# A change to a kernel

A Trainium2 kernel in raw Bass. Each change is traced through the code before it is run; then its result is given, and at the end why.

## The inputs

From the reference program:

~~~python
D_MODEL = 1024
BATCH = 1
SEQ = 256
DEPTH = 2
CHUNK = 64
GDN_HEADS = 8
GDN_DK = 128
GDN_DV = 128
GDN_CONV = 4
GDN_QK = GDN_HEADS * GDN_DK
GDN_V = GDN_HEADS * GDN_DV
GDN_IN = 2 * GDN_QK + 2 * GDN_V + 2 * GDN_HEADS
GDN_DT_MIN = 1e-3
GDN_DT_MAX = 1e-1
S5_GROUP = 16
S5_GROUPS = D_MODEL // S5_GROUP
S5_STATE = 64
S5_DT_MIN = 1e-3
S5_DT_MAX = 1e-1
D_FF = 11 * D_MODEL // 4
N_EXPERTS = 8
TOP_K = 2
D_FF_EXPERT = D_FF // 2
N_EVEN = (DEPTH + 1) // 2
N_ODD = DEPTH // 2
ALPHA = (2 * DEPTH) ** 0.25
BETA_INIT = (8 * DEPTH) ** -0.25
LN_EPS = 1e-5
NORM_EPS = 1e-6
DEPTH_2 = 1
PLE_DIM = 256
CONV_WIDTH = D_MODEL // 2
CONV_HEADS = 8
CONV_K = 3
SGU_WIDTH = D_MODEL // 2
SGU_HEADS = 8
SGU_HEAD_DIM = SGU_WIDTH // SGU_HEADS
CHUNK_2 = 128
MIX_WIDTH = CONV_WIDTH + SGU_WIDTH
IN_PROJ_WIDTH = 3 * CONV_WIDTH + 2 * SGU_WIDTH
N_GROUPS = 4
EXPERTS_PER_GROUP = 8
TOP_K_INNER = 2
D_EXPERT = D_MODEL // 2
EPS = 1e-6
_drawn_inputs = setup_inputs
def setup_inputs(seed=0):
    out = dict(first_inputs(seed))
    for name, value in second_inputs(seed + 1).items():
        if name != "x":
            out[name + "_2"] = value
    return out
def setup_inputs(seed=0):
    import zlib
    import numpy as np
    out = dict(_drawn_inputs(seed))
    spreads = {}
    factors = {'gdn_norm_g': 2.873,
     's5_lam_re': 8.0,
     's5_b_re': 3.083,
     's5_c_re': 3.142,
     'moe_b_router': 8.0,
     'g_sgu_2': 3.185,
     'b_group_2': 6.615,
     'b_router_2': 3.582,
     'g_ple_2': 7.891}
    for name, (base, spread) in spreads.items():
        noise = np.random.default_rng([zlib.crc32(name.encode()), seed]).standard_normal(out[name].shape)
        drawn = base * np.exp(spread * noise) if base else spread * noise
        out[name] = jnp.asarray(drawn.astype(out[name].dtype))
    for name, factor in factors.items():
        out[name] = (out[name] * factor).astype(out[name].dtype)
    return out
~~~

## The kernel

This version passes the check below. Parts that the changes do not touch are left out, as marked.

~~~python
from contextlib import ExitStack
from typing import NamedTuple
import numpy as np
import concourse.bass as bass
from concourse import mybir
F32 = mybir.dt.float32
F32R = mybir.dt.float32r
I32 = mybir.dt.int32
U32 = mybir.dt.uint32
ALU = mybir.AluOpType
ACT = mybir.ActivationFunctionType
AX = mybir.AxisListType
P = 128
SEQ, D = 256, 1024
HALVES, DC = SEQ // P, D // P
HEADS, CHUNK = 8, 64
# ... lines 17 to 34 left out
UNIT = 4096
RING = 3
# ... lines 37 to 45 left out
        self.sem, self.n = sem, 0
# ... lines 47 to 50 left out
def program(nc, I, out, upto="all"):
    ctx = ExitStack()
    with ctx:
# ... lines 54 to 56 left out
        def sem(name):
            if name not in sems:
                sems[name] = ctx.enter_context(nc.semaphore(name))
            return sems[name]
        xres = sb("xres", [P, HALVES, D])
# ... lines 62 to 72 left out
        bank = [psum[:, i, :] for i in range(8)]
# ... lines 74 to 91 left out
        rstd = cs(HALVES, 1)
# ... lines 93 to 122 left out
        ring_r = sb("ring_r", [P, RING, UNIT], F32R)
        xT_r = sb("xT_r", [P, DC, SEQ], F32R)
# ... lines 125 to 143 left out
        ple_low = rounded("ple_low", 0, DC, SEQ)
# ... lines 145 to 169 left out
        x1_high = xT_r.rearrange("p k t -> p (k t)").rearrange("p (h d) -> p h d", h=HALVES)
# ... lines 171 to 182 left out
        def mm(o, lhsT, rhs, start=True, stop=True, **kw):
            return nc.tensor.matmul(o, lhsT, rhs, start=start, stop=stop, **kw)
        TSTAGE = {0: 0, 1: 1, 2: 2, 4: 3, 5: 4, 6: 5}
        D_S5IN, D_GLU, D_WIN2, D_WOUT2, D_PLE, D_END = 0, 8, 24, 44, 52, 60
        WOUT2_ORDER = ((0, 0), (0, 1), (1, 0), (1, 1), (0, 2), (0, 3), (1, 2), (1, 3))
        def dn_place(p):
# ... lines 189 to 194 left out
            if p < D_PLE:
                j, i = WOUT2_ORDER[p - D_WOUT2]
                return U_WOUT2 + j, i
            return U_PLE + 1 + (p - D_PLE) // 4, p % 4
        def dn_columns(p):
            return p < D_GLU or D_WIN2 <= p < D_WIN2 + 12
        def dn_piece(tile, p):
            u, i = dn_place(p)
            if p < D_GLU:
                return tile[:, u % RING, D * i:D * (i + 1)].rearrange("p (k n) -> p k n", k=DC)
            w = tile[:, u % RING, :].rearrange("p (k n) -> p k n", k=DC)
            return w[:, :, i * P:(i + 1) * P] if dn_columns(p) else w[:, 2 * i:2 * i + 2, :]
        def dn_buffer(p):
            t = s5_in_high if p < D_GLU else glu_high if p < D_WIN2 else mix_high if p < D_PLE else ple_high
            return t[:, p % 3, :].rearrange("p (k n) -> p k n", k=DC if dn_columns(p) else 2)
        def dn_high(act, p):
            if p < 3:
                act.wait_ge(sem(f"piece_loaded{p}"), 32)
            else:
                unit_ready(act, dn_place(p)[0])
            if p >= 3:
                act.wait_ge(sem("dense_used"), p - 2)
            act.activation(dn_buffer(p), dn_piece(ring, p), ACT.Copy).then_inc(sem("dense_high"), 1)
        def dn_low(v, p):
            v.wait_ge(sem("dense_high"), p + 1)
            v.tensor_tensor(dn_piece(ring_r, p), dn_piece(ring, p), dn_buffer(p).bitcast(F32), ALU.subtract)\
             .then_inc(sem("dense_low"), 1)
        def dn_columns_tensor(pe, p, o, xh, xlo):
            pe.wait_ge(sem("dense_low"), p + 1)
            wh_, wl_ = dn_buffer(p), dn_piece(ring_r, p)
            for k in range(DC):
                mm(o, wh_[:, k, :], xh[:, k, :], k == 0, False)
                mm(o, wl_[:, k, :], xh[:, k, :], False, False)
                ins = mm(o, wh_[:, k, :], xlo[:, k, :], False, k == DC - 1)
            ins.then_inc(sem("dense_used"), 1)
        def dn_rows_tensor(pe, p, o, xh, xlo):
            pe.wait_ge(sem("dense_low"), p + 1)
            i = dn_place(p)[1]
            wh_, wl_ = dn_buffer(p), dn_piece(ring_r, p)
            for h in range(HALVES):
                t = slice(h * P, (h + 1) * P)
                for k in range(2):
                    kk = 2 * i + k
                    mm(o[h], xh[:, kk, t], wh_[:, k, :], kk == 0, False)
                    mm(o[h], xlo[:, kk, t], wh_[:, k, :], False, False)
                    ins = mm(o[h], xh[:, kk, t], wl_[:, k, :], False, kk == DC - 1)
            ins.then_inc(sem("dense_used"), 1)
# ... lines 242 to 256 left out
            v.reciprocal(rtmp[:, h, :], rtmp[:, h, :]).then_inc(sem("var_inv"), 1)
        def rows_at(n):
            return 4 * ROWS_WRITTEN.index(n)
        def norm_half(v, n, y, xn, h):
            if n < 4:
                quarters = (slice(0, 512), slice(512, 1024))
                if h == 0:
                    v.wait_ge(sem("lnp_loaded"), 32 * (n + 1))
                for f in quarters:
                    ins = v.scalar_tensor_tensor(xn[:, h, f], y[:, h, f], mv[:, h, 0:1], lnp[:, 0, f], ALU.subtract, ALU.mult)
                dve_link(v, ins)
                v.wait_ge(sem("rstd_ready"), 2 * n + h + 1)
                for f in quarters:
                    v.scalar_tensor_tensor(xn[:, h, f], xn[:, h, f], rstd[:, h, :], lnp[:, 1, f], ALU.mult, ALU.add)\
                     .then_inc(sem("rows_normed"), 1)
                return
            v.wait_ge(sem("rstd_ready"), 2 * n + h + 1)
            if n < 7:
                v.tensor_scalar(xn[:, h, :], y[:, h, :], rstd[:, h, :], None, ALU.mult).then_inc(sem("rows_normed"), 2)
            else:
                v.scalar_tensor_tensor(xn[:, h, :], y[:, h, :], rstd[:, h, :], lnp[:, 0, :], ALU.mult, ALU.mult)\
                 .then_inc(sem("rows_normed"), 2)
        def norm_vector(v, n, y, xn):
            for h in range(HALVES):
                norm_half(v, n, y, xn, h)
            v.wait_ge(sem("rows_normed"), rows_at(n) + 4)
        def norm_scalar(act, n):
            for h in range(HALVES):
                norm_root(act, n, h)
        def norm_root(act, n, h):
            act.wait_ge(sem("var_inv"), 2 * n + h + 1)
            act.activation(rstd[:, h, :], rtmp[:, h, :], ACT.Sqrt).then_inc(sem("rstd_ready"), 1)
        def turn_bank(n, h, q):
            return bank[2 * h + q if n < 2 else 4 + 2 * h + q]
        def turn_half(pe, n, xn, h):
            for q in range(2):
                rows = max(m for m in ROWS_WRITTEN if m <= n)
                pe.wait_ge(sem("rows_normed"), rows_at(rows) + 2 * h + (q + 1 if rows < 4 else 2))
                for c in range(4):
                    ins = pe.transpose(turn_bank(n, h, q)[:, c * P:(c + 1) * P],
                                       xn[:, h, (4 * q + c) * P:(4 * q + c + 1) * P], ident)
                ins.then_inc(sem("turned"), 1)
        def turn_tensor(pe, n, xn):
            t = TSTAGE[n]
            for h in range(HALVES):
                if n > 0 or h > 0:
                    turn_half(pe, n, xn, h)
# ... lines 304 to 333 left out
        S = cw(HEADS, P)
# ... lines 335 to 383 left out
        def gd_low(v, s):
            v.wait_ge(sem("gdn_high"), 1 + s + 1)
            v.tensor_tensor(gd_piece(ring_r, s), gd_piece(ring, s), gd_buffer(s).bitcast(F32), ALU.subtract)\
# ... lines 387 to 407 left out
        def gdn_tensor(pe):
            for c in range(QKV):
# ... lines 410 to 412 left out
                wh_, wl_, o = gd_buffer(c), gd_piece(ring_r, c), bank[c % 4][:, 0:SEQ]
                for k in range(DC):
                    mm(o, wh_[:, k, :], gxh[:, k, :], k == 0, False)
                    mm(o, wl_[:, k, :], gxh[:, k, :], False, False)
                    ins = mm(o, wh_[:, k, :], gxl[:, k, :], False, k == DC - 1)
# ... lines 418 to 422 left out
            def z_piece(j, i):
                s = QKV + 4 * j + i
                gd_split(pe, s)
                wh_, wl_ = gd_buffer(s), gd_piece(ring_r, s)
                for h in range(HALVES):
                    o, t = bank[4 + 2 * j + h][:, :], slice(h * P, (h + 1) * P)
                    for k in range(2):
                        kk = 2 * i + k
                        mm(o, gxh[:, kk, t], wh_[:, k, :], kk == 0, False)
                        mm(o, gxl[:, kk, t], wh_[:, k, :], False, False)
                        ins = mm(o, gxh[:, kk, t], wl_[:, k, :], False, kk == DC - 1)
# ... lines 434 to 448 left out
            for G in range(NGRP):
# ... lines 450 to 463 left out
                for i in range(HD):
                    for c, r in enumerate(CH):
                        kk = kT[:, h0 + i, h * P + CHUNK * c:h * P + CHUNK * (c + 1)]
                        mm(bank_own(4 + G % 2)[r, i, :], kk, kk)
# ... lines 468 to 586 left out
            turn_half(pe, 0, xres, 0)
            projected(1, 1)
            awake(10, 4)
        def gdn_scalar(act):
# ... lines 591 to 595 left out
            for c in range(QKV + 3):
                if c < QKV:
                    act.wait_ge(sem("qkv_ps"), c + 1)
                    act.activation(qkvT[:, c, :], bank[c % 4][:, 0:SEQ], ACT.Copy, scale=conv_w[:, c, TAPS - 1:TAPS])\
# ... lines 600 to 609 left out
            act.activation(beta[:, :, :], ba[:, :, 0:HEADS], ACT.Exp, scale=-1.0).then_inc(sem("gates_act"), 1)
            act_link(act, act.activation(sp_a[:, :, :], sp_a[:, :, :], ACT.Exp, scale=-1.0))
# ... lines 612 to 630 left out
            def rows_scaled(G):
                h, h0 = G // 2, HD * (G % 2)
                act.wait_ge(sem("krows_ps"), G + 1)
                for dst, by in ((kd, kd_s), (kbg, kbg_s)):
                    for i in range(HD):
                        act.activation(dst[:, HD * G + i, :], bank[0][:, i * P:(i + 1) * P], ACT.Copy, scale=by[:, h, h0 + i:h0 + i + 1])
                act.wait_ge(sem("vrows_ps"), G + 1)
                for i in range(HD):
                    ins = act.activation(vb[:, HD * G + i, :], bank[1][:, i * P:(i + 1) * P], ACT.Copy, scale=beta[:, h, h0 + i:h0 + i + 1])
# ... lines 640 to 681 left out
            for h in range(HALVES):
                norm_root(act, 0, h)
                turn_half_evacuate(act, 0, None, xT_r, h)
        def gdn_vector(v):
# ... lines 686 to 853 left out
            def x_low(h):
                for q in range(2):
                    o = (slice(None), slice(4 * q, 4 * q + 4), slice(h * P, (h + 1) * P))
                    v.wait_ge(sem("xT_ready"), 2 * h + q + 1)
                    v.tensor_tensor(xl[o], bank3(2 * h + q), xT_r[o].bitcast(F32), ALU.subtract).then_inc(sem("xl_ready"), 1)
            for h in range(HALVES):
                for j in range(2):
# ... lines 861 to 863 left out
                    xs = xres[:, h, 512 * j:512 * j + 512]
                    ins = v.scalar_tensor_tensor(xs, xs, ALPHA, bank[4 + 2 * j + h][:, :], ALU.mult, ALU.add)
                    norm_stats(v, 0, xres, h, j, ins)
                norm_half(v, 0, xres, xres, h)
# ... lines 868 to 874 left out
        def load_norm(eng, n):
            eng.dma_start(lnp[:, 0, :], I["ln_rows"][n, 0]).then_inc(sem("lnp_loaded"), 16)
            eng.dma_start(lnp[:, 1, :], I["ln_rows"][n, 1]).then_inc(sem("lnp_loaded"), 16)
# ... lines 878 to 940 left out
        def ffn_tensor(pe):
            for s, (kind, b, c) in enumerate(FF_ORDER[:FF_LAST]):
                pe.wait_ge(sem("ffn_split"), s + 1)
                wh_, wl_ = ff_buffer(s), ff_piece(ring_r, s)
                f = ff_chunk(b, c)
                if kind == "d":
                    pe.wait_ge(sem("ffn_hid"), f + 1)
                    hh, hl = ff_hh[:, f % 3, :], ff_hl[:, f % 3, :]
                    for h in range(HALVES):
                        t = slice(h * P, (h + 1) * P)
                        for j in range(2):
                            n = slice(512 * j, 512 * j + 512)
                            o = bank[2 * h + j][:, :]
                            mm(o, hh[:, t], wh_[:, n], f == 0, False)
                            mm(o, hl[:, t], wh_[:, n], False, False)
                            ins = mm(o, hh[:, t], wl_[:, n], False, f == NCH - 1)
                else:
# ... lines 958 to 960 left out
                    for k in range(DC):
                        mm(o, wh_[:, k, :], xT_r[:, k, :], k == 0, False)
                        mm(o, wl_[:, k, :], xT_r[:, k, :], False, False)
                        ins = mm(o, wh_[:, k, :], xl[:, k, :], False, k == DC - 1)
                ins.then_inc(sem("ffn_used"), 1)
            for h in range(HALVES):
                t = slice(h * P, (h + 1) * P)
                for s in range(FF_LAST, FF_PIECES):
# ... lines 969 to 972 left out
                    wh_, wl_, hh, hl = ff_buffer(s), ff_piece(ring_r, s), ff_hh[:, f % 3, :], ff_hl[:, f % 3, :]
                    for j in range(2):
                        n = slice(512 * j, 512 * j + 512)
                        o = bank[2 * h + j][:, :]
                        mm(o, hh[:, t], wh_[:, n], False, False)
                        mm(o, hl[:, t], wh_[:, n], False, False)
                        ins = mm(o, hh[:, t], wl_[:, n], False, f == NCH - 1)
                ins.then_inc(sem("ffn_used"), 1)
        def ffn_scalar(act):
            for s in range(FF_PIECES + 5):
# ... lines 983 to 1004 left out
                for i, at_ in enumerate((26, 29, 33, 37)):
                    if at_ <= s < at_ + 2:
# ... lines 1007 to 1009 left out
                        for g2 in range(2):
                            act.activation(bt[:, :, plane, S5_STATE * g2:S5_STATE * (g2 + 1)], t[:, :, :], ACT.Copy,
                                           scale=half_mask[:, g2:g2 + 1]).then_inc(sem("s5_masked"), 1)
# ... lines 1013 to 1015 left out
                if s == 8:
                    act.wait_ge(sem("s5_args"), 2)
                    act.activation(sn, th, ACT.Sin).then_inc(sem("s5_polar"), 1)
                    act.activation(t0, th, ACT.Sin, scale=0.5).then_inc(sem("s5_polar"), 1)
            assert FF_PIECES % 3 == 0
            for p in range(3):
                dn_high(act, D_S5IN + p)
            norm_scalar(act, 1)
            turn_evacuate(act, 1, None, xT_r)
# ... lines 1025 to 1030 left out
        def ffn_vector(v):
            for s in range(FF_PIECES + 5):
# ... lines 1033 to 1037 left out
                if s < FF_PIECES:
                    v.wait_ge(sem("ffn_high"), s + 1)
                    v.tensor_tensor(ff_piece(ring_r, s), ff_piece(ring, s), ff_buffer(s).bitcast(F32), ALU.subtract)\
# ... lines 1041 to 1047 left out
            for p in range(2):
                dn_low(v, D_S5IN + p)
            for h in range(HALVES):
                v.wait_ge(sem("ffn_used"), FF_LAST + h + 1)
                for j in range(2):
                    xs = xres[:, h, 512 * j:512 * j + 512]
                    ins = v.scalar_tensor_tensor(xs, xs, ALPHA, bank[2 * h + j][:, :], ALU.mult, ALU.add)
                    norm_stats(v, 1, xres, h, j, ins)
            norm_vector(v, 1, xres, xres)
            for h in range(HALVES):
                for q in range(2):
                    o = (slice(None), slice(4 * q, 4 * q + 4), slice(h * P, (h + 1) * P))
                    v.wait_ge(sem("xT_ready"), 4 + 2 * h + q + 1)
                    v.tensor_tensor(s5_x_low[o], bank3(2 * h + q), xT_r[o].bitcast(F32), ALU.subtract)\
                     .then_inc(sem("xl_ready"), 1)
            dn_low(v, D_S5IN + 2)
# ... lines 1064 to 1226 left out
        def s5_tensor(pe):
            def projected(c):
                if c >= 2:
                    pe.wait_ge(sem("s5_u_done"), c - 1)
                dn_columns_tensor(pe, D_S5IN + c, bank[c % 2][:, 0:SEQ], xT_r, s5_x_low)
# ... lines 1232 to 1279 left out
            def turned(h, q):
                pe.wait_ge(sem("glu_summed"), 2 * q + h + 1)
                for c in range(4):
                    ins = pe.transpose(bank[2 * q + h][:, c * P:(c + 1) * P],
                                       xres[:, h, 512 * q + c * P:512 * q + (c + 1) * P], ident)
# ... lines 1285 to 1291 left out
            def last_rows(h):
                t = slice(h * P, (h + 1) * P)
                for i in range(1, 4):
                    p = D_GLU + 12 + i
                    if h == 0:
                        pe.wait_ge(sem("dense_low"), p + 1)
                    wh_, wl_ = dn_buffer(p), dn_piece(ring_r, p)
                    for k in range(2):
                        kk = 2 * i + k
                        mm(bank[6 + h][:, :], xT_r[:, kk, t], wh_[:, k, :], False, False)
                        mm(bank[6 + h][:, :], hid_low[:, kk, t], wh_[:, k, :], False, False)
                        ins = mm(bank[6 + h][:, :], xT_r[:, kk, t], wl_[:, k, :], False, kk == DC - 1)
                ins.then_inc(sem("dense_used"), 1 + h)
            pe.wait_ge(sem("s5_gelu"), 2 * DC)
            pe.wait_ge(sem("ln_scaled"), 2)
            for j in range(4):
                for i in range(4 if j < 3 else 1):
                    pe.wait_ge(sem("hid_split"), 2 * i + 2)
                    dn_rows_tensor(pe, D_GLU + 4 * j + i, (bank[2 * j][:, :], bank[2 * j + 1][:, :]), xT_r, hid_low)
# ... lines 1311 to 1321 left out
        def s5_scalar(act):
# ... lines 1323 to 1333 left out
            for c in range(DC):
# ... lines 1335 to 1341 left out
                if c + 3 < DC:
                    dn_high(act, D_S5IN + c + 3)
                act.wait_ge(sem("dense_used"), D_S5IN + c + 1)
                act.activation(uT[:, c, :], bank[c % 2][:, 0:SEQ], ACT.Copy).then_inc(sem("s5_u_done"), 1)
            for q in range(DC):
                if q == DC - 1:
                    act.wait_ge(sem("s5_in_ps"), DC)
                    for i in range(3):
                        dn_high(act, D_GLU + i)
# ... lines 1351 to 1354 left out
                act.activation(xT_r[:, q, :], y, ACT.Gelu).then_inc(sem("s5_gelu"), 1)
                act.activation(s5_hid[:, q, :], y, ACT.Gelu).then_inc(sem("s5_gelu"), 1)
            load_norm(act, 2)
            for p in range(D_GLU + 3, D_GLU + 8):
                dn_high(act, p)
            def gate(j, h):
                act.wait_ge(sem("dense_used"), D_GLU + (8, 14 + 2 * h)[j])
                if j > 0:
                    act.wait_ge(sem("glu_done"), h + 1)
                act.activation(glu_s[:, h, :], bank[4 * j + 2 + h][:, :], ACT.Sigmoid).then_inc(sem("glu_sig"), 1)
# ... lines 1365 to 1367 left out
            for p in range(D_GLU + 8, D_GLU + 11):
                dn_high(act, p)
            gate(0, 0)
            gate(0, 1)
            for p in range(D_GLU + 11, D_WIN2):
                dn_high(act, p)
            split_high(act, 0, 0)
            gate(1, 0)
            evacuated(0, 0)
            evacuated(1, 0)
            gate(1, 1)
            evacuated(0, 1)
            norm_root(act, 2, 0)
            evacuated(1, 1)
            norm_root(act, 2, 1)
# ... lines 1383 to 1395 left out
        def s5_vector(v):
# ... lines 1397 to 1430 left out
            dn_low(v, D_S5IN + 3)
# ... lines 1432 to 1435 left out
            for q in range(DC + 2):
                if q < DC:
                    turned_in(q)
                for c in (2 * q + 4, 2 * q + 5):
                    if c < DC:
                        dn_low(v, D_S5IN + c)
# ... lines 1442 to 1451 left out
            dn_low(v, D_GLU)
            v.tensor_scalar(sums_ln[:, 0, :], bank[0][:, 0:EXPERTS], -1.0, None, ALU.mult)
            v.tensor_tensor(sums_ln[:, 1, :], bank[0][:, EXPERTS:2 * EXPERTS], b_r1, ALU.add).then_inc(sem("ln_scaled"), 1)
            dn_low(v, D_GLU + 1)
            hid_split(v, DC - 1)
            for p in range(D_GLU + 2, D_GLU + 11):
                dn_low(v, p)
            def summed(j, h):
# ... lines 1460 to 1462 left out
                xs = xres[:, h, 512 * j:512 * j + 512]
                v.scalar_tensor_tensor(xs, xs, ALPHA, glu_t, ALU.mult, ALU.add).then_inc(sem("glu_summed"), 1)
            def moments(j, h):
                v.wait_ge(sem("glu_summed"), 2 * j + h + 1)
                ins = v.bn_stats(stats[:, h, j, :], xres[:, h, 512 * j:512 * j + 512])
                if j == 1:
                    row_moments(v, 2, h, ins)
            for h in range(HALVES):
                summed(0, h)
                moments(0, h)
                for p in ((D_GLU + 11, D_GLU + 12), (D_GLU + 13, D_GLU + 14, D_GLU + 15))[h]:
                    dn_low(v, p)
# ... lines 1475 to 1477 left out
            v.wait_ge(sem("lnp_loaded"), 32 * 3)
# ... lines 1479 to 1482 left out
        def centre(v, h, q):
            f = slice(512 * q, 512 * q + 512)
            ins = v.scalar_tensor_tensor(centred[:, h, f], xres[:, h, f], mv[:, h, 0:1], lnp[:, 0, f], ALU.subtract, ALU.mult)
            if q == 1:
                dve_link(v, ins)
        def scale_rows(v, h):
            v.wait_ge(sem("rstd_ready"), 2 * 2 + h + 1)
            for q in range(2):
                f = slice(512 * q, 512 * q + 512)
                v.scalar_tensor_tensor(xres[:, h, f], centred[:, h, f], rstd[:, h, :], lnp[:, 1, f], ALU.mult, ALU.add)\
                 .then_inc(sem("rows_normed"), 1)
        def hid_split(v, z):
            v.wait_ge(sem("s5_gelu"), 2 * z + 2)
            v.tensor_tensor(hid_low[:, z, :], s5_hid[:, z, :], xT_r[:, z, :].bitcast(F32), ALU.subtract)\
# ... lines 1497 to 1510 left out
        xn = ew(HALVES, D)
        emb = ew(HALVES, D)
# ... lines 1513 to 1634 left out
        def moe1_tensor(pe):
# ... lines 1636 to 1660 left out
            def up(e, name, o):
                n = FF_BLOCKS[int(name[1])] * P
                slots = slice(P * (e % 2), P * (e % 2) + P)
                for ab in range(2):
                    i = 2 * M1_STREAM.index(name) + ab
                    pe.wait_ge(sem("m1_split"), NH * e + i + 1)
                    for k in range(DC // 2):
                        kk = DC // 2 * ab + k
                        ins = three(o[:, 0:n], xeh[:, kk, slots], xel[:, kk, slots], half_home(e, i), slice(n * k, n * k + n),
                                    kk == 0, kk == DC - 1)
# ... lines 1671 to 1756 left out
        def moe1_scalar(act):
# ... lines 1758 to 1765 left out
            def outputs(e):
                if e < EXPERTS:
                    act.wait_ge(ped, M1_PE[e - 1, "d2b"])
                for i in range(2):
                    if e == EXPERTS:
                        act.wait_ge(ped, M1_PE[LAST_EXPERT, ("d2a", "d2b")[i]])
                    act.activation(OUT_HIGH[(e - 1) % 2][:, 512 * i:512 * i + 512], bank[4 + i][:, :], ACT.Copy,
                                   scale=gate_slot[:, (e - 1) % 2:(e - 1) % 2 + 1]).then_inc(step, 1)
# ... lines 1774 to 1786 left out
            for h in range(HALVES):
                act.wait_ge(sem("rows_normed"), rows_at(2) + 2 * h + 2)
                act.activation(x1_high[:, h, :], xres[:, h, :], ACT.Copy).then_inc(sem("rows_high"), 1)
# ... lines 1790 to 1836 left out
        def moe1_vector(v):
# ... lines 1838 to 1840 left out
            def low_rows(h):
                v.wait_ge(sem("rows_high"), h + 1)
                v.tensor_tensor(x1_low[:, h, :], xres[:, h, :], x1_high[:, h, :].bitcast(F32), ALU.subtract)\
# ... lines 1844 to 1848 left out
            for h in range(HALVES):
                v.wait_ge(sem("rstd_ready"), 2 * 2 + h + 1)
                ins = v.scalar_tensor_tensor(lgE[:, h, :], lg[:, h, 0:EXPERTS], rstd[:, h, :], sums_ln[:, 1, :], ALU.mult, ALU.add)
# ... lines 1852 to 1879 left out
            def combined(e, *parts):
                for i in parts:
                    v.wait_ge(ped, M1_PE[e, f"c{i}"])
                    xs = xres[:, i // 2, 512 * (i % 2):512 * (i % 2) + 512]
# ... lines 1884 to 1955 left out
        def residual_vector(v, n, alpha):
            for h in range(HALVES):
                for j in range(2):
                    f = slice(512 * j, 512 * j + 512)
                    ins = v.scalar_tensor_tensor(xres[:, h, f], xres[:, h, f], alpha, yacc[:, h, f], ALU.mult, ALU.add)
                    norm_stats(v, n, xres, h, j, ins)
# ... lines 1962 to 2130 left out
        def moe2_scalar(act):
            act.wait_ge(sem("logits_ps"), 2 * HALVES)
            for h in range(HALVES):
                act.wait_ge(sem("rstd_ready"), 2 * 5 + h + 1)
                act.activation(x6_high[:, h, :], xres[:, h, :], ACT.Copy, scale=rstd[:, h, :]).then_inc(sem("rows_high"), 1)
# ... lines 2136 to 2142 left out
            def gathered(g, i):
                act.wait_ge(ped, M2_PE[g, f"x{i}"])
                for c in range(2):
                    q = 2 * i + c
                    ins = act.activation(xe_packs[q // 4][:, q % 4, :], packs_bank(i, g < 0)[:, 2 * P * c:2 * P * (c + 1)], ACT.Copy,
                                         scale=g_cols[:, 1, q:q + 1])
                ins.then_inc(step, 1)
            def outputs(g):
# ... lines 2151 to 2153 left out
                for i in range(2):
                    if g == PACKS:
                        act.wait_ge(ped, M2_PE[LAST_PACK, ("d1", "d3")[i]])
                    act.activation(out_even[:, 0, 512 * i:512 * i + 512], bank[4 + i][:, :], ACT.Copy,
                                   scale=gate_slot[:, (g - 1) % 2:(g - 1) % 2 + 1]).then_inc(step, 1)
# ... lines 2159 to 2180 left out
        def moe2_vector(v):
            for h in range(HALVES):
                logits = bank[2 + h][:, 0:GROUPS2 + EXPERTS2]
                v.wait_ge(sem("logits_ps"), HALVES + h + 1)
                v.wait_ge(sem("rstd_ready"), 2 * 5 + h + 1)
                if h == 0:
                    v.memset(lgE[:, :, GROUPS2:8], -3.0e38)
                v.scalar_tensor_tensor(lgE[:, h, 0:GROUPS2], logits[:, 0:GROUPS2], rstd[:, h, :], b_r2[:, 0:GROUPS2],
                                       ALU.mult, ALU.add)
                ins = v.scalar_tensor_tensor(lg[:, h, 0:GROUPS2 + EXPERTS2], logits, rstd[:, h, :], b_r2, ALU.mult, ALU.add)
# ... lines 2191 to 2205 left out
            for h in range(HALVES):
                v.wait_ge(sem("rows_high"), HALVES + h + 1)
                v.scalar_tensor_tensor(x6_low[:, h, :], xres[:, h, :], rstd[:, h, :], x6_high[:, h, :].bitcast(F32),
# ... lines 2209 to 2227 left out
            def combined(g):
                for i in range(4) if g < PACKS else (0, 2, 1, 3):
                    v.wait_ge(ped, M2_PE[g, f"c{i}"])
                    xs = xres[:, i // 2, 512 * (i % 2):512 * (i % 2) + 512]
# ... lines 2232 to 2266 left out
        OVER_SUM = (xres, xres, xres)
# ... lines 2268 to 2343 left out
        def overflow_scalar(act, n):
            nb = len(OVER_BLOCKS[n])
            step = sem(f"over_step{n}")
            with act.If(over_flag(act, n) == 1):
                with act.Fori(0, OVER_EXPERTS[n]) as it:
                    over_wait(act, n, it, 2)
                    for c in range(DC):
# ... lines 2351 to 2353 left out
                        else:
                            act.activation(xeT[:, c, :], src, ACT.Copy, scale=g_cols[:, 1, c:c + 1])
# ... lines 2356 to 2366 left out
        def overflow_vector(v, n, flag=None):
            nb = len(OVER_BLOCKS[n])
            step = sem(f"over_step{n}")
            rank, gate = ((mask1, comb1), (mask2, comb2), (mask2, comb2))[n]
            with v.If((over_flag(v, n) if flag is None else flag) == 1):
                v.tensor_scalar(iota_over, iota, float(OVER_FIRST[n] + 1), None, ALU.add).then_inc(step, 1)
                with v.Fori(0, OVER_EXPERTS[n]) as it:
                    over_wait(v, n, it, 0)
                    for h in range(HALVES):
                        v.tensor_scalar(sel[:, h, :], iota_over, rank[:, h, it].unsqueeze(1), None, ALU.is_equal)
                    for h in range(HALVES):
                        ins = v.tensor_scalar(selg[:, h, :], iota_over, rank[:, h, it].unsqueeze(1), gate[:, h, it].unsqueeze(1),
                                              ALU.is_equal, ALU.mult)
                    ins.then_inc(step, 1)
                    for b, nch in enumerate(OVER_BLOCKS[n]):
                        over_wait(v, n, it, 5 + 6 * b)
                        v.tensor_tensor(e_hid[:, 0:nch * P], e_silu[0][:, 0:nch * P], bank[1][:, 0:nch * P], ALU.mult)\
                         .then_inc(step, 1)
                        over_wait(v, n, it, 7 + 6 * b)
                        v.tensor_copy(e_hidT[:, 0:nch, :], bank3(2)[:, 0:nch, :]).then_inc(step, 1)
                    over_wait(v, n, it, 5 + 6 * nb)
                    for i in range(4):
                        y = OVER_SUM[n][:, i // 2, 512 * (i % 2):512 * (i % 2) + 512]
                        ins = v.tensor_tensor(y, y, bank[i][:, :], ALU.add)
                    ins.then_inc(step, 1)
                over_wait(v, n, OVER_EXPERTS[n], 0)
                if n == 1:
                    overflow_vector(v, 2)
        mw = Carver(work, moe_end, WORK)
        NC2 = CW // P
        zT = mw(NC2, SEQ + CONV2_TAPS - 1)
        cT = mw(NC2, SEQ)
        ycT = mw(NC2, SEQ)
        ug = mw(HALVES, CW)
        vg = mw(HALVES, CW)
        wsT = mw(SGU_HEADS, P)
        g_sgu = mw(CW)
        r_diag = mw(HALVES, P)
        r_cols, r_cols2 = mw(SEQ), mw(SEQ)
        vst = mw(HALVES, 6)
        vmv = mw(HALVES, 2)
        vrs = mw(HALVES, 1)
        SD = CW // SGU_HEADS
        w_ple = work[:, X2_AT:X2_AT + 2 * D].rearrange("p (k n) -> p k n", k=2)
        pT = front[:, PT_AT:].rearrange("p (k t) -> p k t", k=2)
        ple_whole = work[:, 0:DC * SEQ].rearrange("p (k t) -> p k t", k=DC)
# ... lines 2413 to 2419 stand in the diff
            for h in range(HALVES):
                for q in range(2):
                    o = (slice(None), slice(4 * q, 4 * q + 4), slice(h * P, (h + 1) * P))
                    act.wait_ge(sem("xT_ready"), 4 * t + 2 * h + q + 1)
                    act.activation(xT_r[o], x2_whole[o], ACT.Copy).then_inc(sem("x_rounded"), 1)
        def x2_split(v, n, *halves):
            m = 0 if n == 4 else 1
            for h in halves or range(HALVES):
                for q in range(2):
                    o = (slice(None), slice(4 * q, 4 * q + 4), slice(h * P, (h + 1) * P))
                    v.wait_ge(sem("x_rounded"), 10 * m + 2 * h + q + 1)
                    v.tensor_tensor(x2_low[o], x2_whole[o], xT_r[o].bitcast(F32), ALU.subtract).then_inc(sem("x_split"), 1)
        def mix2_tensor(pe):
            pe.wait_ge(sem("x_split"), 4)
            for j in range(3):
                for c in range(NC2):
                    dn_columns_tensor(pe, D_WIN2 + NC2 * j + c, bank[2 * j + c // 2][:, SEQ * (c % 2):SEQ * (c % 2) + SEQ],
                                      xT_r, x2_low)
                if j == 0:
                    pe.wait_ge(sem("mix2_operand"), HALVES)
                    for h in range(HALVES):
                        ins = mm(bank[6][:, h * P:(h + 1) * P], ones, r_diag[:, h, :])
                    ins.then_inc(sem("side_ps"), 1)
            for j in range(2):
                if j == 1:
                    pe.wait_ge(sem("c_done"), NC2)
                o = tuple(bank[6 + h if j == 0 else h][:, :] for h in range(HALVES))
                if j == 0:
                    pe.wait_ge(sem("side_kept"), 2)
                for i in range(4):
                    dn_rows_tensor(pe, D_WIN2 + 12 + 4 * j + i, o, xT_r, x2_low)
            def mixed():
                pe.wait_ge(sem("z2_done"), NC2)
                pe.wait_ge(sem("mix2_operand"), HALVES + 1)
                for h in range(HALVES):
                    pe.wait_ge(sem("v_normed"), h + 1)
                    for e in range(SGU_HEADS):
                        ins = mm(bank[2 + h][:, SD * e:SD * (e + 1)], wsT[:, e, :], vg[:, h, SD * e:SD * (e + 1)])
                    ins.then_inc(sem("mixed_ps"), 1)
            def gates_turned():
                pe.wait_ge(sem("gelu2_done"), 2 * HALVES)
                for h in range(HALVES):
                    pe.wait_ge(sem("ysgu_done"), h + 1)
                    for c in range(NC2):
# ... lines 2464 to 2466 left out
            for p, (j, i) in enumerate(WOUT2_ORDER):
# ... lines 2468 to 2474 left out
                if p < 6:
                    dn_rows_tensor(pe, D_WOUT2 + p, (bank[4 + 2 * j][:, :], bank[5 + 2 * j][:, :]), y2_high, y2_low)
            def last_rows(h):
                t = slice(h * P, (h + 1) * P)
                for p in (6, 7):
                    if h == 0:
                        pe.wait_ge(sem("dense_low"), D_WOUT2 + p + 1)
                    wh_, wl_, i = dn_buffer(D_WOUT2 + p), dn_piece(ring_r, D_WOUT2 + p), WOUT2_ORDER[p][1]
                    for k in range(2):
                        kk = 2 * i + k
                        mm(bank[6 + h][:, :], y2_high[:, kk, t], wh_[:, k, :], False, False)
                        mm(bank[6 + h][:, :], y2_low[:, kk, t], wh_[:, k, :], False, False)
                        ins = mm(bank[6 + h][:, :], y2_high[:, kk, t], wl_[:, k, :], False, kk == DC - 1)
                ins.then_inc(sem("dense_used"), 1)
            def turned(h, q):
                pe.wait_ge(sem("rows_normed"), rows_at(5) + 2 * q + h + 1)
                for c in range(4):
                    ins = pe.transpose(bank[4 + 2 * q + h][:, c * P:(c + 1) * P],
                                       xres[:, h, 512 * q + c * P:512 * q + (c + 1) * P], ident)
# ... lines 2494 to 2516 left out
        def mix2_scalar(act):
            mix2_loads(act)
            for c in range(NC2):
                dn_high(act, D_WIN2 + 3 + c)
                if c == 0:
                    norm_scalar(act, 4)
                act.wait_ge(sem("dense_used"), D_WIN2 + 2 * (c // 2) + 2)
                act.activation(cT[:, c, :], bank[c // 2][:, SEQ * (c % 2):SEQ * (c % 2) + SEQ], ACT.Copy).then_inc(sem("c_done"), 1)
            for p in range(D_WIN2 + 7, D_WIN2 + 17):
                dn_high(act, p)
# ... lines 2527 to 2529 left out
            dn_high(act, D_WIN2 + 17)
            dn_high(act, D_WIN2 + 18)
            for j in range(2):
                for h in range(HALVES):
                    act.wait_ge(sem("dense_used"), D_WIN2 + 16 + 4 * j)
                    act.activation((ug, vg)[j][:, h, :], bank[6 + h if j == 0 else h][:, :], ACT.Gelu_apprx_tanh,
                                   scale=rstd[:, h, :]).then_inc(sem("gelu2_done"), 1)
                if j == 0:
                    for p in (D_WIN2 + 19, D_WOUT2, D_WOUT2 + 1):
                        dn_high(act, p)
# ... lines 2540 to 2542 left out
            for p in range(D_WOUT2 + 2, D_WOUT2 + 6):
                dn_high(act, p)
# ... lines 2545 to 2547 left out
            for p in range(D_WOUT2 + 6, D_PLE):
                dn_high(act, p)
            norm_scalar(act, 5)
        def mix2_vector(v):
            for h in range(HALVES):
                row_sums(v, 4, xres, h)
            dn_low(v, D_WIN2 + 3)
            for h in range(HALVES):
                v.wait_ge(sem("rstd_ready"), 2 * 4 + h + 1)
                v.tensor_scalar(r_diag[:, h, :], ident, rstd[:, h, :], None, ALU.mult).then_inc(sem("mix2_operand"), 1)
# ... lines 2558 to 2560 left out
            for p in range(D_WIN2 + 4, D_WIN2 + 8):
                dn_low(v, p)
# ... lines 2563 to 2566 left out
            for c in range(NC2):
                dn_low(v, D_WIN2 + 8 + c)
# ... lines 2569 to 2571 left out
                v.wait_ge(sem("dense_used"), D_WIN2 + NC2 + 2 * (c // 2) + 2)
# ... lines 2573 to 2575 left out
            for c in range(NC2):
                dn_low(v, D_WIN2 + 12 + c)
# ... lines 2578 to 2582 left out
                v.wait_ge(sem("dense_used"), D_WIN2 + 2 * NC2 + 2 * (c // 2) + 2)
                v.tensor_tensor(ycT[:, c, :], ycT[:, c, :], bank[4 + c // 2][:, SEQ * (c % 2):SEQ * (c % 2) + SEQ], ALU.mult)\
                 .then_inc(sem("conv2_done"), 1)
            dn_low(v, D_WIN2 + 16)
# ... lines 2587 to 2589 left out
            for p in (D_WIN2 + 17, D_WIN2 + 18, D_WIN2 + 19, D_WOUT2, D_WOUT2 + 1):
                dn_low(v, p)
# ... lines 2592 to 2601 left out
            dn_low(v, D_WOUT2 + 2)
            for h in range(HALVES):
# ... lines 2604 to 2606 left out
                v.tensor_tensor(vg[:, h, :], vg[:, h, :], ug[:, h, :], ALU.mult).then_inc(sem("ysgu_done"), 1)
            for p in range(D_WOUT2 + 3, D_WOUT2 + 6):
                dn_low(v, p)
# ... lines 2610 to 2613 left out
            for p in range(D_WOUT2 + 6, D_PLE):
                dn_low(v, p)
            def summed(h, j):
                v.wait_ge(sem("dense_used"), D_WOUT2 + 6 + (h + 1) * j)
                xs = xres[:, h, 512 * j:512 * j + 512]
                v.tensor_tensor(xs, xs, bank[4 + 2 * j + h][:, :], ALU.add).then_inc(sem("rows_normed"), 1)
            def moments(h, j):
                v.wait_ge(sem("rows_normed"), rows_at(5) + 2 * j + h + 1)
                return v.bn_stats(stats[:, h, j, :], xres[:, h, 512 * j:512 * j + 512])
# ... lines 2623 to 2630 left out
            summed(0, 1)
            row_moments(v, 5, 0, moments(0, 1))
            evacuated(0, 0)
            evacuated(1, 0)
            summed(1, 1)
            evacuated(0, 1)
            ins = moments(1, 1)
            evacuated(1, 1)
            row_moments(v, 5, 1, ins)
        def late_loads(act):
            act.dma_start(lnp[:, 0, :], I["g_final"]).then_inc(sem("lnp_loaded"), 16)
        def emb_tensor(pe, j, h):
            pe.wait_ge(sem("p_loaded"), 32)
            for k in range(2):
                ins = mm(bank[4 + h][:, :], pT[:, k, h * P:(h + 1) * P], w_ple[:, k, 512 * j:512 * j + 512], k == 0, k == 1)
            ins.then_inc(sem("side_ps"), 1)
        def emb_scalar(act, j, h):
            act.wait_ge(sem("side_ps"), 1 + 2 * j + h + 1)
            act.activation(emb[:, h, 512 * j:512 * j + 512], bank[4 + h][:, :], ACT.Copy).then_inc(sem("side_kept"), 1)
        QUARTERS = (0, 2, 1, 3)
        def quarter(t, i):
            return t[:, 4 * (i % 2):4 * (i % 2) + 4, P * (i // 2):P * (i // 2) + P]
        def sums_tensor(pe):
            for i in QUARTERS:
                pe.wait_ge(sem("m2_dve"), M2_DVE[PACKS, f"c{i}"])
                for c in range(4):
                    ins = pe.transpose(combine_bank(i)[:, c * P:(c + 1) * P],
                                       xres[:, i // 2, 512 * (i % 2) + c * P:512 * (i % 2) + (c + 1) * P], ident)
                ins.then_inc(sem("turned"), 1)
            awake(12, 0)
        def sums_evacuate(v):
            for m, i in enumerate(QUARTERS):
                v.wait_ge(sem("turned"), 4 * TSTAGE[6] + m + 1)
                v.tensor_tensor(quarter(ple_whole, i), combine_bank(i).rearrange("p (c t) -> p c t", c=4),
                                bc(g_cols[:, 2, 4 * (i % 2):4 * (i % 2) + 4], 2, P), ALU.mult).then_inc(sem("xT_ready"), 1)
        def sums_round(act):
            for m, i in enumerate(QUARTERS):
                act.wait_ge(sem("xT_ready"), 4 * TSTAGE[6] + m + 1)
                act.activation(quarter(xT_r, i), quarter(ple_whole, i), ACT.Copy).then_inc(sem("x_rounded"), 1)
        def sums_split(v):
            for m, i in enumerate(QUARTERS):
                v.wait_ge(sem("x_rounded"), 10 + m + 1)
                v.tensor_tensor(quarter(ple_low, i), quarter(ple_whole, i), quarter(xT_r, i).bitcast(F32), ALU.subtract)\
# ... lines 2674 to 2712 stand in the diff
        @block.sync
        def _(sp):
            sp.dma_start(xT[:, :, :], I["x_cols"]).then_inc(sem("first_loaded"), 16)
            def load(u, src, n=UNIT):
                sp.dma_start(slot(u)[:, 0:n], src).then_inc(sem(f"unit_loaded{u % RING}"), 16)
            def dense(u, first):
                load(u, I["w_dense"][DENSE_AT[first] + u - first])
            def released(u):
                if u < 0:
                    return
                if u < U_Z:
                    sp.wait_ge(sem("qkv_ps"), 4 * (u + 1))
                elif u < U_WOUT:
                    sp.wait_ge(sem("z_ps"), 2 * (u - U_Z + 1))
                elif u < U_FFN:
                    sp.wait_ge(sem("wout_ps"), 3 + u - U_WOUT)
                elif u < U_S5IN:
                    last = max(s for s in range(FF_PIECES) if ff_unit(s) == u)
                    sp.wait_ge(sem("ffn_used"), last + 1 if last < FF_LAST else FF_PIECES)
                elif u < U_GLU:
                    sp.wait_ge(sem("dense_used"), D_S5IN + 4 * (u - U_S5IN + 1))
                elif u < U_MOE1:
                    sp.wait_ge(sem("dense_used"), D_GLU + 4 * (u - U_GLU + 1))
                elif u < U_WIN2:
                    sp.wait_ge(sem("m1_split"), 2 * (u - U_MOE1 + 1))
                elif u < U_WOUT2:
                    sp.wait_ge(sem("dense_used"), D_WIN2 + 4 * (u - U_WIN2 + 1))
                elif u < U_MOE2:
                    sp.wait_ge(sem("dense_used"), D_WOUT2 + 6 + 2 * (u - U_WOUT2))
            def dense_phase(first, n):
                for u in range(first, first + n):
                    released(u - RING)
                    dense(u, first)
            for i in range(4):
                sp.dma_start(ring[:, 0, i * D:(i + 1) * D], I["w_dense"][DENSE_AT[U_QKV]][:, i * D:(i + 1) * D])\
                  .then_inc(sem(f"piece_loaded{i}" if i < 3 else "unit_loaded0"), 16)
            for u in range(1, RING):
                dense(u, U_QKV)
            for name, dst in (("w_ba", w_ba), ("a_log", a_log), ("dt_bias", dt_bias),
                              ("norm_g", norm_g), ("consts", consts[:, :, :]), ("early", early[:, :, :]), ("x_rows", xres[:, :, :]),
                              ("g_cols", g_cols), ("conv2_w", conv2_w), ("b_sp", b_sp), ("s5_d", s5_d)):
                sp.dma_start(dst, I[name]).then_inc(sem("small_loaded"), 16)
            load_norm(sp, 0)
# ... lines 2756 to 2775 left out
            if LAST >= 3:
# ... lines 2777 to 2783 left out
                for i in (1, 0):
                    sp.wait_ge(sem("ffn_used"), FF_PIECES - 2 - 2 * i)
                    sp.dma_start(lnp[:, i, :], I["ln_rows"][1, i]).then_inc(sem("lnp_loaded"), 16)
# ... lines 2787 to 2814 left out
            if LAST >= 6:
                sp.wait_ge(sem("dense_used"), D_WOUT2)
# ... lines 2817 to 2840 left out
            src = xn if LAST == 7 else xres
# ... lines 2842 to 2846 left out
        def _(pe):
            gdn_tensor(pe)
            turn_tensor(pe, 0, xres)
            phase_end(pe, 1)
            if LAST >= 2:
# ... lines 2852 to 2854 left out
                turn_tensor(pe, 1, xres)
            if LAST >= 3:
                s5_tensor(pe)
            if LAST >= 4:
# ... lines 2859 to 2861 left out
                turn_half(pe, 4, xres, 0)
                turn_half(pe, 4, xres, 1)
# ... lines 2864 to 2874 left out
        def _(act):
# ... lines 2876 to 2881 left out
            if LAST >= 4:
                moe1_scalar(act)
                overflow_scalar(act, 0)
                for p in range(D_WIN2, D_WIN2 + 3):
                    dn_high(act, p)
                norm_scalar(act, 3)
# ... lines 2888 to 2891 left out
            if LAST >= 6:
                moe2_scalar(act)
                overflow_scalar(act, 1)
                for p in range(D_PLE, D_PLE + 2):
                    dn_high(act, p)
                sums_round(act)
                dn_high(act, D_PLE + 2)
# ... lines 2899 to 2901 left out
        def _(v):
# ... lines 2903 to 2908 left out
            if LAST >= 4:
                flag = moe1_vector(v)
                overflow_vector(v, 0, flag)
                for h in range(HALVES):
                    row_sums(v, 3, xres, h)
                for h in range(HALVES):
                    norm_half(v, 3, xres, xres, h)
# ... lines 2916 to 2927 left out
        def _(g):
# ... lines 2929 to 2932 left out
            if LAST >= 4:
                for p in range(D_WIN2, D_WIN2 + 3):
                    dn_low(g, p)
                x2_split(g, 4, 0)
                phase_end(g, 4)
            if LAST >= 6:
                for p in range(D_PLE, D_PLE + 2):
                    dn_low(g, p)
# ... lines 2941 to 2945 left out
    I = {name: nc.dram_tensor(name, a.shape, F32, kind="ExternalInput").ap() for name, a in arrays.items()}
# ... lines 2947 to 3052 left out
~~~

## The check

Each version is built for the chip and then run in the instruction-level simulator with its race detector on. The run must end, and the outputs must be finite and agree with the reference within bounds. A version can fail by a data race, a semaphore race, a deadlock, NaN or inf, wrong values, a read of memory that it has not written, or a refusal by the build. The simulator fills memory that was never written with NaN and refuses most reads of bytes that still belong to an earlier tile.

## Change 1, to the kernel above

~~~diff
--- before.py
+++ after.py
@@ -2413,7 +2413,7 @@
         x2_whole = work[:, X2_AT:X2_AT + DC * SEQ].rearrange("p (k t) -> p k t", k=DC)
         assert X2_AT + 3 * DC * SEQ <= moe_end and s5_tmp_at == S5_TMP, (moe_end, s5_tmp_at)
         assert mw.at <= EXTRA_AT, mw.at
-        ple_g = ug.rearrange("p a b -> p (a b)")[:, 0:512]
+        ple_g = [ug[:, i, :] for i in range(2)]
         ple_t = vg.rearrange("p a b -> p (a b)")[:, 0:512]
         def x2_round(act, n):
             t = TSTAGE[n]
@@ -2674,39 +2674,60 @@
                  .then_inc(sem("x_split"), 1)
         def ple_tensor(pe):
             pe.wait_ge(sem("x_split"), 14)
-            for j in range(2):
-                for i in range(4):
-                    dn_rows_tensor(pe, D_PLE + 4 * j + i, (bank[4 + 2 * j][:, :], bank[5 + 2 * j][:, :]), xT_r, ple_low)
+            for p in range(5):
+                j = p // 4
+                dn_rows_tensor(pe, D_PLE + p, (bank[4 + 2 * j][:, :], bank[5 + 2 * j][:, :]), xT_r, ple_low)
+            for h in range(HALVES):
+                t = slice(h * P, (h + 1) * P)
+                for i in range(1, 4):
+                    p = D_PLE + 4 + i
+                    if h == 0:
+                        pe.wait_ge(sem("dense_low"), p + 1)
+                    wh_, wl_ = dn_buffer(p), dn_piece(ring_r, p)
+                    for k in range(2):
+                        kk = 2 * i + k
+                        mm(bank[6 + h][:, :], xT_r[:, kk, t], wh_[:, k, :], False, False)
+                        mm(bank[6 + h][:, :], ple_low[:, kk, t], wh_[:, k, :], False, False)
+                        ins = mm(bank[6 + h][:, :], xT_r[:, kk, t], wl_[:, k, :], False, kk == DC - 1)
+                ins.then_inc(sem("dense_used"), 1)
         def ple_scalar(act):
             late_loads(act)
             dn_high(act, D_PLE + 3)
             norm_scalar(act, 6)
-            for p in range(D_PLE + 4, D_END):
+            def gate(i):
+                act.wait_ge(sem("dense_used"), D_PLE + (4, 4, 6, 7)[i])
+                if i >= 2:
+                    act.wait_ge(sem("ple_done"), i - 1)
+                act.activation(ple_g[i % 2], bank[4 + i][:, :], ACT.Sigmoid, scale=rstd[:, i % 2, :]).then_inc(sem("ple_sig"), 1)
+            for p in range(D_PLE + 4, D_END - 1):
                 dn_high(act, p)
-            for i in range(4):
-                act.wait_ge(sem("dense_used"), D_PLE + 4 + 4 * (i // 2))
-                if i >= 1:
-                    act.wait_ge(sem("ple_done"), i)
-                act.activation(ple_g, bank[4 + i][:, :], ACT.Sigmoid, scale=rstd[:, i % 2, :]).then_inc(sem("ple_sig"), 1)
-            norm_scalar(act, 7)
+            gate(0)
+            gate(1)
+            dn_high(act, D_END - 1)
+            for h in range(HALVES):
+                gate(2 + h)
+                norm_root(act, 7, h)
         def ple_vector(v):
             v.wait_ge(sem("dense_low"), D_PLE + 2)
             dn_low(v, D_PLE + 2)
             for h in range(HALVES):
                 row_sums(v, 6, xres, h)
-            for p in range(D_PLE + 3, D_END):
+            for p in range(D_PLE + 3, D_END - 1):
                 dn_low(v, p)
             v.wait_ge(sem("side_kept"), 2 + 4)
             for i in range(4):
                 j, h = i // 2, i % 2
+                if i == 1:
+                    dn_low(v, D_END - 1)
                 v.wait_ge(sem("ple_sig"), i + 1)
-                ins = v.tensor_tensor(ple_t, ple_g, emb[:, h, 512 * j:512 * j + 512], ALU.mult)
+                ins = v.tensor_tensor(ple_t, ple_g[h], emb[:, h, 512 * j:512 * j + 512], ALU.mult)
                 ins.then_inc(sem("ple_done"), 1)
                 v.wait_ge(sem("ple_done"), i + 1)
                 xs = xres[:, h, 512 * j:512 * j + 512]
                 norm_stats(v, 7, xres, h, j, v.tensor_tensor(xs, xs, ple_t, ALU.add))
-            v.wait_ge(sem("lnp_loaded"), 32 * 4 + 16)
-            norm_vector(v, 7, xres, xn)
+                if j == 1:
+                    v.wait_ge(sem("lnp_loaded"), 32 * 4 + 16)
+                    norm_half(v, 7, xres, xn, h)
         LAST = {"gdn": 1, "ffn": 2, "s5": 3, "moe1": 4, "mix2": 5, "moe2": 6, "all": 7}[upto]
         STORES = HALVES
         block = ctx.enter_context(nc.Block())
~~~

### Trace

**Step 1: the hunks.**
- `ple_g`: was the first 512 columns of `ug`, now a list `ug[:, 0, :]`, `ug[:, 1, :]`.
- `ple_tensor`: five pieces go through `dn_rows_tensor`. Pieces 57 to 59 are then run with h outermost into banks 6 and 7, with one `dense_used` increment per half.
- `ple_scalar`: `gate(i)` with new `dense_used` and `ple_done` values; `dn_high` of 59 moves after two gates; `norm_root` is placed per half.
- `ple_vector`: `dn_low` of 59 moves into trip i == 1; `ple_g[h]`; `norm_half` in trips 2 and 3 instead of `norm_vector`.

**Step 2: shapes.** `CW` is the convolution width, 512 by `CONV_WIDTH`, which agrees with `NC2 = CW // P` and the two 256-column slices per bank. `ug[:, i, :]` is therefore [128, 512], equal to bank and `emb` slices. The ScalarE reads PSUM and writes SBUF at fp32. All operands are legal.

**Step 3: do the pieces and PSUM groups add up?** With D_PLE = 52, p = 52..55 has j = 0 and goes to banks 4 and 5. p = 56 has j = 1 and i = `dn_place(56)[1]` = 56 % 4 = 0, so kk = 0 and 1, and start is true at kk = 0 in banks 6 and 7. The later loop has i = 1, 2, 3, pieces 57, 58, 59, and kk = 2..7, all with start false. Stop comes at kk = 7. Each bank holds one group, cleared once. Both halves receive all eight k and all three products, so the sums are complete.

**Step 4: `dense_used` values.** Entry is 52 if earlier phases count one per piece. The mix2 tail gives 6 + 1 + 1, and the s5 tail gives 1 + 2 for its three pieces. The PLE phase then gives 53..57, 58 after h = 0 and 59 after h = 1.
- It ends at 59, not 60. Does a wait need 60? The printed waits in this phase are `D_PLE + (4, 4, 6, 7)[i]`, that is 56, 56, 58, 59, and `dn_high`'s p − 2, at most 57. All are reached. `released` in the printed branches asks for nothing of PLE. The lines left out of the sync block cannot be checked.

**Step 5: buffer reuse.** Pieces 57, 58, 59 use slots 0, 1, 2 of `ple_high`, and all three must stay live through h = 1. `dn_high(59)` writes slot 2, last used by piece 56, and waits for 57, which is piece 56's matmul increment. Piece 58 waits for 56, meaning piece 55 is done. No piece 60 exists to overwrite slot 0. In `ring_r` each of the four pieces has its own quarter of the unit, so the low halves stay too.

**Step 6: can the engines deadlock?**
- ScalarE: high 56, 57, 58 need `dense_used` 54, 55, 56. gate(0) and gate(1) need 56, and neither waits for VectorE. High 59 needs 57.
- VectorE: low 55..58, then `side_kept`, then trip 0 needs `ple_sig` 1 from gate(0). Trip 1 starts with `dn_low(59)`, needing `dense_high` 60, which follows gate(1) and `dense_used` 57. TensorE gives 57 from low 56, already issued.
- TensorE h = 0 waits for `dense_low` 58, 59, 60; the last comes from trip 1. Then 58 opens gate(2).
- gate(2) needs `ple_done` 1, from trip 0. Trip 2 uses `ple_sig` 3, takes stats, and `norm_root(7, 0)` waits for `var_inv` 15. VectorE then waits for `rstd_ready` 15, which that root gives.
- gate(3) needs 59 and `ple_done` 2; trip 3 follows, then `var_inv` 16 and `rstd_ready` 16.
No cycle appears. This takes `norm_stats` to run the row moments of its own h at j = 1. Its body is left out, but gdn's `norm_half` directly after each half's j loop needs that.

**Step 7: gate buffer races.** gate(2) overwrites `ple_g[0]`, read by trip 0's multiply. The `ple_done` wait for 1 is met only by that multiply, since the increments come in order from VectorE. gate(3) overwrites `ple_g[1]` after `ple_done` 2. gate(1) writes the other half, so it does not touch what trip 0 reads.

**Step 8: `rstd`.** `norm_root(7, 0)` rewrites `rstd[:, 0, :]` between gate(2) and gate(3). gate(3) scales by `rstd[:, 1, :]`, still the n = 6 value; it is replaced only by the root after it. gate(2)'s read of column 0 is finished before its `ple_sig`, which `var_inv` 15 depends on. No stale or torn scale results.

**Step 9: bank collisions.** gates 0 and 1 read banks 4 and 5 while TensorE writes 6 and 7. gate(2) reads bank 6 while h = 1 writes bank 7. The PSUM page of the Trainium skill states that different banks run clean. gate(3) follows the final matmul increment; TensorE matmuls complete in program order by the skill's tensor engine page.

**Step 10: the early `xn` write.** `norm_half(v, 7, xres, xn, 0)` now writes `xn[:, 0, :]` after `dense_used` 58, when TensorE may still read `xT_r`, `ple_low`, `ple_high` and `ring_r` for h = 1. Formerly gate 3 held it until every matmul had ended. Does `xn` share bytes with any of these? `xT_r` and `ring_r` are tensors of their own. `xn = ew(HALVES, D)` comes from a carver whose base is left out, and so is the body of `rounded("ple_low", 0, ...)`. An overlap would be a race, but the printed lines do not establish one. This stays the open risk. `emb[:, 1, 512:1024]`, read in trip 3, is a separate carving from `xn`.

**Step 11: the other new bytes.** `ug[:, 1, :]` is new in this phase. Its mix2 use ends when the `ysgu_done` multiply reads it, long before. `ple_t` lies in `vg`, disjoint. Whether an alias covers it lies in lines left out.

**Step 12: the removed wait and the final norm.** `norm_vector` ended in a VectorE wait for `rows_at(7) + 4`. `norm_half` still adds 2 per half to `rows_normed`, so the total is unchanged. The store runs on the sync queue, and its wait line is left out; VectorE's own wait never ordered that queue. The `lnp_loaded` wait for 144 now precedes each half's read of `lnp[:, 0, :]`. `norm_half` reads `xres[:, h, :]` after `rstd_ready`, which depends on stats over both adds.

**Step 13: weighing.** The counts, gates, roots, banks and buffer slots all close. The riskiest new access is the early write of `xn[:, 0, :]` beside the h = 1 matmuls. No printed line shows an overlap, and separate names and carvings speak for disjoint bytes, but nothing proves it. A data race there would be the leading failure. The forecast is a pass with that reserve.

Verdict before the run: it passes the check (chance of passing: 66 in 100).

### Result

The version failed with a data race.

~~~text
RaceCondition: Single-core race (core 0)
READ(sb_small) without proper synchronization with prior op WRITE(sb_small) which is Activation instruction #872, but this READ is only synchronized with Activation instructions through #871.
Prior Instruction I-12527 : ACT Activation wait:S[var_inv]>=13 out=[dt.float32@sb_small_set+28:[[56, 128], [1, 1]]] in=[dt.float32@sb_small_set+30:[[56, 128], [1, 1]], 0, 1, 0] func=ActivationFunctionType.Sqrt  update:S[rstd_ready]++1
Current Instruction I-12540 : ACT Activation wait:S[dense_used]>=56 out=[dt.float32@sb_work_set+12726:[[30208, 128], [1, 512]]] in=[dt.float32@psum_set+2048:[[4096, 128], [1, 512]], 0, dt.float32@sb_small_set+28:[[56, 128], [1, 1]], 0] func=ActivationFunctionType.Sigmoid  update:S[ple_sig]++1
~~~

## Trying a fix

The prior write, Activation #872 (`var_inv` >= 13), is `norm_root(act, 6, 0)`; the current read, waiting for `dense_used` 56, is `gate(0)` taking `rstd[:, 0, :]` as scale. Count 56 ends piece 55, whose low half needed `dn_high` of 55, issued just before that root: coverage through #871. Highs 56, 57 and 58 wait only for 54, 55 and 56. Before the change, `dn_high` of 59 also preceded the gates; its wait for 57 depends on `dn_high` of 56, issued after both roots. Moving it behind `gate(1)` removed that order. `gate(1)` has the same slip with `rstd[:, 1, :]`; gates 2 and 3 wait for 58 and 59. A repair must wait for both roots: `rstd_ready` 14, once, before `gate(0)`, leaving piece 59 late.

~~~diff
--- before.py
+++ after.py
@@ -2702,4 +2702,5 @@
             for p in range(D_PLE + 4, D_END - 1):
                 dn_high(act, p)
+            act.wait_ge(sem("rstd_ready"), 2 * 6 + HALVES)
             gate(0)
             gate(1)
~~~

Count 14 arrives only when both n = 6 roots have completed, so gates 0 and 1 read finished scales. Both roots stand earlier in the same queue and need only `var_inv` 13 and 14, so the wait adds no cycle; the increments to 15 and 16 come after it in program order. A second fault could still show: the early write of `xn[:, 0, :]` beside the h = 1 matmuls rests on carvings left out. That reserve remains, but a pass is likelier. Chance of passing: 77 in 100.

The patched version passed the check.

The message names only `gate(0)` and column 0, and the pass bears out that cause; that `gate(1)` lacked the same order follows from its wait for 56, not from a message. The patch orders both and keeps piece 59 late (not run on a chip). Count 14 makes `gate(0)` wait for the second root too, where 13 would do. "Highs 56, 57 and 58 wait only for 54, 55 and 56" omits `unit_ready(act, dn_place(p)[0])`, whose body is left out; by the message, no wait before `gate(0)` proved a ScalarE instruction past #871 complete. No race on the early `xn` write was raised; no further place shows the slip.

## Why change 1 failed

The rule comes from the message: ScalarE program order alone does not order a read after a write on that same engine. A wait for a semaphore value that descends from the producer itself, or from a compute instruction issued after it on that engine, does. Before the change, the wait for 57 gave both gates that cover.

The vector engine page of the Trainium skill measured a stale read where a ScalarE accumulator output is the next op's `scale`, and names one intervening DVE op among the remedies. Here a root and three copies intervene, so harm on a chip seems unlikely, by inference from that measurement (not run).

The trace in hindsight. Step 6 recorded "gate(0) and gate(1) need 56, and neither waits for VectorE" and tested this only for deadlock. Step 8 asked about `rstd`, but only whether `norm_root(7, ...)` overwrites it too early. Neither asked what proves an n = 6 root finished before its gate reads it; ScalarE issue order was silently taken as enough. Step 8's "No stale or torn scale results" was therefore unproven, and step 13's claim that gates and roots "all close" was false.

Step 5 even noted that piece 59 waits for 57, without noting that its move behind two gates drops this cover.

Step 10 left the early `xn` write as the open risk, and step 13 ranked it as the leading failure. The patched version keeps that write, and the check raised no race on it. The counts in steps 3 to 5 hold when recounted.

To carry over. When a wait is moved behind an instruction, lowered or removed, trace the values still waited for back to the last instruction on that same engine that they prove complete. Compare that with every producer on that engine of what the instruction reads, its tensor inputs as well as a pointer operand such as a `scale`.
